# A change to a kernel

A Trainium2 kernel in raw Bass. Each change is traced through the code before it is run; then its result is given, and at the end why.

## The inputs

From the reference program:

~~~python
D_MODEL = 2048
BATCH = 1
SEQ = 256
DEPTH = 2
MIX_WIDTH = D_MODEL
SWA_WIDTH = MIX_WIDTH // 2
DN_WIDTH = MIX_WIDTH - SWA_WIDTH
HEAD_DIM = 64
N_Q_HEADS = SWA_WIDTH // HEAD_DIM
KV_GROUP = 8
N_KV_HEADS = N_Q_HEADS // KV_GROUP
WINDOW = 128
BLOCK = 128
ROPE_THETA = 10000.0
DN_HEAD_DIM = 128
DN_HEADS = DN_WIDTH // DN_HEAD_DIM
CONV_WIDTH = 4
CHUNK = 64
N_EXPERTS = 16
N_GROUPS = 4
EXPERTS_PER_GROUP = N_EXPERTS // N_GROUPS
TOP_K = 2
D_EXPERT = D_MODEL // 4
ALPHA = (2 * DEPTH) ** 0.25
BETA_INIT = (8 * DEPTH) ** -0.25
LN_EPS = 1e-5
RMS_EPS = 1e-6
SWA_KV_DIM = N_KV_HEADS * HEAD_DIM
DN_QKV_DIM = 3 * DN_WIDTH
PROJ_SIZES = (SWA_WIDTH, SWA_KV_DIM, SWA_KV_DIM, DN_QKV_DIM, DN_WIDTH, DN_HEADS, DN_HEADS)
PROJ_DIM = sum(PROJ_SIZES)
kernel_name = "hymba_swa_sink_gdn_grouped_moe_deepnorm"
_drawn_inputs = setup_inputs
def setup_inputs(seed: int = 0) -> dict:
    key = jax.random.key(seed)
    ks = jax.random.split(key, 20)
    f32 = jnp.float32
    def nrm(k, shape, scale):
        return jax.random.normal(k, shape, f32) * scale
    x = nrm(ks[0], (BATCH, SEQ, D_MODEL), 1.0)
    positions = jnp.broadcast_to(jnp.arange(SEQ, dtype=jnp.int32), (BATCH, SEQ))
    w_in = nrm(ks[1], (DEPTH, D_MODEL, PROJ_DIM), D_MODEL ** -0.5)
    attn_sinks = nrm(ks[2], (DEPTH, N_Q_HEADS), 0.5)
    conv_w = nrm(ks[3], (DEPTH, CONV_WIDTH, DN_QKV_DIM), CONV_WIDTH ** -0.5)
    a_log = jnp.log(jax.random.uniform(ks[4], (DEPTH, DN_HEADS), f32, 1.0, 16.0))
    dt = jnp.exp(jax.random.uniform(ks[5], (DEPTH, DN_HEADS), f32, math.log(1e-3), math.log(1e-1)))
    dt_bias = dt + jnp.log(-jnp.expm1(-dt))
    dn_norm_w = 1.0 + nrm(ks[6], (DEPTH, DN_HEAD_DIM), 0.02)
    w_out = nrm(ks[7], (DEPTH, MIX_WIDTH, D_MODEL), MIX_WIDTH ** -0.5 * BETA_INIT)
    ln1_g = 1.0 + nrm(ks[8], (DEPTH, D_MODEL), 0.02)
    ln1_b = nrm(ks[9], (DEPTH, D_MODEL), 0.02)
    router_w = nrm(ks[10], (D_MODEL, N_EXPERTS), D_MODEL ** -0.5)
    router_bias = nrm(ks[11], (N_EXPERTS,), 0.01)
    w_gate = nrm(ks[12], (DEPTH, N_EXPERTS, D_MODEL, D_EXPERT), D_MODEL ** -0.5)
    w_up = nrm(ks[13], (DEPTH, N_EXPERTS, D_MODEL, D_EXPERT), D_MODEL ** -0.5)
    w_down = nrm(ks[14], (DEPTH, N_EXPERTS, D_EXPERT, D_MODEL), D_EXPERT ** -0.5 * BETA_INIT)
    ln2_g = 1.0 + nrm(ks[15], (DEPTH, D_MODEL), 0.02)
    ln2_b = nrm(ks[16], (DEPTH, D_MODEL), 0.02)
    return {"x": x, "positions": positions, "w_in": w_in, "attn_sinks": attn_sinks,
            "conv_w": conv_w, "a_log": a_log, "dt_bias": dt_bias, "dn_norm_w": dn_norm_w,
            "w_out": w_out, "ln1_g": ln1_g, "ln1_b": ln1_b, "router_w": router_w,
            "router_bias": router_bias, "w_gate": w_gate, "w_up": w_up, "w_down": w_down,
            "ln2_g": ln2_g, "ln2_b": ln2_b}
def setup_inputs(seed=0):
    import zlib
    import numpy as np
    out = dict(_drawn_inputs(seed))
    spreads = {}
    factors = {'attn_sinks': 4.108, 'dn_norm_w': 3.969}
    for name, (base, spread) in spreads.items():
        noise = np.random.default_rng([zlib.crc32(name.encode()), seed]).standard_normal(out[name].shape)
        drawn = base * np.exp(spread * noise) if base else spread * noise
        out[name] = jnp.asarray(drawn.astype(out[name].dtype))
    for name, factor in factors.items():
        out[name] = (out[name] * factor).astype(out[name].dtype)
    return out
~~~

## The kernel

This version passes the check below. Parts that the changes do not touch are left out, as marked.

~~~python
import math
from contextlib import ExitStack
import numpy as np
import concourse.bass as bass
from concourse import mybir
F32 = mybir.dt.float32
F32R = mybir.dt.float32r
I32 = mybir.dt.int32
ACT = mybir.ActivationFunctionType
ALU = mybir.AluOpType
AX = mybir.AxisListType
P = 128
# ... lines 13 to 21 left out
class Signal:
    def __init__(self, sem, per):
        self.sem, self.per = sem, per
    def at(self, turn, n):
        return turn * self.per + n
class Steps:
    def __init__(self, eng, counted, turn):
        self.eng, self.counted, self.turn, self.n = eng, counted, turn, 0
# ... lines 30 to 32 left out
    def sync(self):
        self.eng.wait_ge(self.counted.sem, self.counted.at(self.turn, self.n))
# ... lines 35 to 37 left out
    def close(self):
        if self.counted.per != self.n:
            raise ValueError(f"{self.counted.sem.name} takes {self.n} steps a turn, not {self.counted.per}")
# ... lines 41 to 45 left out
def trunk(nc, x_in, positions, w_in, attn_sinks, conv_w, a_log, dt_bias, dn_norm_w, w_out, ln1_g, ln1_b,
# ... lines 47 to 58 left out
    n_exp = router_w.shape[1]
    F = w_gate.shape[3]
    FC = F // P
    EPG = n_exp // N_GROUPS
    EXTRA = 2 * T // SLOTS
    TURNS = n_exp + EXTRA
    assert n_exp % 2 == 0 and EXTRA % 2 == 0
    ALPHA = float((2 * depth) ** 0.25)
    HALF = n_dn // 2
    PANEL = 512
    PIECE = 4 * PANEL
    assert (T, NT, KC, HALF * P, FC) == (2 * P, 2, 16, PANEL, 4) and n_kv == 2 and dk == P
    off_kv = q_dim
    off_dn = q_dim + 2 * kv_dim
    off_z = off_dn + 3 * dn_dim
    off_ab = off_z + dn_dim
    assert 2 * n_dn == 16 and n_exp == 16
    IN_PANELS = [("kv", off_kv), ("q", 0), ("q", PANEL)]
    IN_PANELS += [("dn", off_dn + which * dn_dim + half * PANEL) for half in range(2) for which in range(3)]
    IN_PANELS += [("z", off_z), ("z", off_z + PANEL)]
    N_IN = len(IN_PANELS)
    N_OUT = D // PANEL
    MIX_PIECES = 4 * (N_IN - 1 + N_OUT)
    FAST = [1, 2, 3, 4, 5, 6, 7, 8, 9, 10, 13]
    N_FAST = len(FAST)
    HW = PANEL // 2
    PLAIN = [i for i in range(N_IN + N_OUT) if i not in FAST]
    ORDER = [(i, j) for i in range(1, N_IN) for j in range(4)]
    ORDER += [(i, j) for i in (N_IN, N_IN + 1) for j in range(2)]
    ORDER += [(i, j) for j in (2, 3) for i in (N_IN, N_IN + 1)]
    ORDER += [(i, j) for i in (N_IN + 2, N_IN + 3) for j in range(4)]
    assert len(ORDER) == MIX_PIECES
    SCATTER_BANKS = [4, 5, 6, 7, 1, 3, 4, 1]
    GATHER_BANKS = [0, 1, 3, 0]
    DOWN_ORDER = [1, 2, 3, 0]
    PART_BANKS = [4, 7]
    POOL_FINAL = [(0, 1024, 1536), (0, 1536, 2048), (1, 1792, 2048)]
    DVE_FINAL = [(0, 0, 512), (0, 512, 1024), (1, 0, 512), (1, 512, 1024), (1, 1024, 1536), (1, 1536, 1792)]
    NORM_BANKS = [4, 6, 7, 5]
    XT_BANKS = [[0, 1, 2, 3, 4, 5, 6, 7], [0, 1, 6, 7, 2, 3, 0, 1]]
    PAIR_OF_BANKS = {0: (0, 4), 11: (2, 3), 12: (0, 1), 14: (2, 3)}
    FAST_BANKS = {1: (1, 2, 3, 6), 13: (2, 3, 0, 1)}
    FAST_BANKS.update({i: (0, 1, 2, 3) for i in range(2, 11)})
    PRODUCTS = [("P1", 0, 0), ("P2", 1, 0), ("P6", 1, 1), ("P5", 2, 0), ("P7", 2, 1), ("P4", 3, 1), ("P3", 3, 0)]
    FIRST_IN_BANK = ("P1", "P2", "P5", "P4")
    TURNED = list(range(3, 9))
    SWAPPED = ("P5", "P7", "P4", "P3")
    EXP_SLOTS = 12
    PAIR_PIECES = 24
    EXTRA_SLOTS, FIRST = 4, 5
# ... lines 109 to 116 stand in the diff
    lead_last = {home: g for g, home in LEAD_HOME.items()}
    for g in range(LEAD + FIRST, LEAD_PIECES):
        late = g >= LEAD_PIECES - EXP_SLOTS
        usable = [home for home in range(LEAD + FIRST) if 3 * late <= home < LEAD or (LEAD <= home < LEAD + 2 and g < PAIR_PIECES + 16 and lead_last[home] < PAIR_PIECES)]
        LEAD_HOME[g] = min(usable, key=lambda home: lead_last[home])
        lead_last[LEAD_HOME[g]] = g
    LEAD_USES = [sum(home == s for home in LEAD_HOME.values()) for s in range(LEAD + FIRST)]
    assert all(uses <= 2 * LEAD_PAIRS for uses in LEAD_USES)
    PAIR_COUNTED = PAIR_PIECES - 2
    assert MIX_PIECES % RING == 0 and PAIR_PIECES == 2 * EXP_SLOTS
    MIX_USES = MIX_PIECES // RING
    GATHER_TURNS = ((0, 1), (2,), (3,), ())
    LEVELS = P.bit_length() - 1
    N_FLAGS = 3 * n_exp
    AB_AT, TAPS_AT, COLS_AT = T, T + 64, T + 64 + 12 * n_dn
    assert COLS_AT + 2 * depth * KC <= PANEL
    ctx = ExitStack()
    with ctx:
        def sb(name, shape, dt=F32):
            return ctx.enter_context(nc.sbuf_tensor(name, shape, dt))
        def signal(name, per):
            return Signal(ctx.enter_context(nc.semaphore(name)), per)
        ring = sb("ring", [P, RING + 2, PIECE])
        x_nat = sb("x_nat", [P, NT, D])
        x_t = sb("x_t", [P, KC * T])
        xT = x_t[:, :].rearrange("p (c t) -> p c t", c=KC)
        spare = ring[:, RING:RING + 2, :].rearrange("p r n -> p (r n)")
        def combined(m, which):
            at = (m % 2) * 6 * HW + which * 2 * HW
            return spare[:, at:at + 2 * HW].rearrange("p (a n) -> p a n", a=2)
        mix_acc = sb("mix_acc", [P, KC * T])
        mixT = mix_acc[:, :].rearrange("p (c t) -> p c t", c=KC)
        acc = mix_acc[:, :].rearrange("p (t d) -> p t d", t=NT)
        region_a = sb("region_a", [P, 7168])
        region_a_at = nc.sbuf_base - 4 * 7168
        probs = region_a[:, 0:6144].rearrange("p (h k) -> p h k", h=n_q)
        def dn_mat(i):
            return region_a[:, i * 1024:(i + 1) * 1024].rearrange("p (t h c) -> p t h c", t=NT, h=HALF)
        decay, l_t, a_t = (dn_mat(i) for i in range(3))
        inv_t = dn_mat(4)
        BLK = P // 2
        blocks = [slice(0, BLK), slice(BLK, P)]
        def dn_blocks(at):
            return region_a[:, at:at + 512].rearrange("p (t h c) -> p t h c", t=NT, h=HALF)
        inv_c, invt_c, masked = dn_blocks(3072), dn_blocks(3584), dn_blocks(5120)
        act_n = region_a[:, 0:PANEL]
        hid_n = region_a[:, PANEL:2 * PANEL]
        hid_t = region_a[:, 2 * PANEL:3 * PANEL].rearrange("p (f s) -> p f s", f=FC)
# ... lines 165 to 169 left out
        assert 1792 + 2 * D + NT * P <= 6144
        region_bq = sb("region_b", [P, 4 * PIECE])
        region_b, conv_sq = region_bq[:, 0:3 * PIECE], region_bq[:, 3 * PIECE:]
        kv_w = region_b[:, PIECE:PIECE + KC * 2 * kv_dim].rearrange("p (k n) -> p k n", k=KC)
        assert PIECE + KC * 2 * kv_dim <= 6144
# ... lines 175 to 243 left out
        before = sb("before", [P, EPG, EPG])
# ... lines 245 to 263 left out
        w_fold = w_rout[:, :, n_exp:2 * n_exp]
        ln1_cols = sb("ln1_cols", [P, 2, depth, KC])
        fold_parts = sb("fold_parts", [P, 2, n_exp])
        beta_w = sb("beta_w", [P, n_exp])
        sinks = sb("sinks", [P, n_q])
        a_log_b = sb("a_log_b", [P, n_dn])
        dt_b = sb("dt_b", [P, n_dn])
        dn_w = small(P)
        taps_nat = small(P, rows=4 * 3 * n_dn)
        taps = small(4 * 3 * n_dn)
        mx = small(NT, n_q)
        sink_e = small(NT, n_q)
        row_sum = small(NT, n_q)
        gates = small(10, NT, n_dn)
        g_nat = small(NT, n_dn)
        beta = small(NT, n_dn)
        gc = small(3, n_dn)
        gfac = small(4, n_dn)
        gate_rows = small(2, 64)
        gate_rows_t = small(P)
        rms = small(4, HALF)
        stats = sb("stats", [P, NT, D // PANEL, 6])
        mean_var = sb("mean_var", [P, NT, 2])
        ln2_cols = sb("ln2_cols", [P, 2, depth, KC])
        ln2_rows = region_b[0:2 * depth * KC, 0:P]
        ln_s = sb("ln_s", [P, 3, NT])
        r = sb("r", [P, 10, NT, n_exp])
        cmp_a = sb("cmp_a", [P, NT * N_GROUPS, EPG, EPG])
        cmp_b = sb("cmp_b", [P, NT * N_GROUPS, EPG, EPG])
        gr = sb("gr", [P, 3, NT, N_GROUPS])
        cum = sb("cum", [P, 2, N_FLAGS])
        flags = sb("flags", [P, N_FLAGS])
        ext = sb("ext", [P, 3, EXTRA])
        slot_of = sb("slot_of", [P, NT, TURNS + 2])
        gate_of = sb("gate_of", [P, NT, TURNS + 2])
        pairs_f = sb("pairs_f", [P, 1])
        pairs = sb("pairs", [P, depth + 1], I32)
        last_pairs = sb("last_pairs", [P, depth], I32)
        pair_n = sb("pair_n", [P, 1], I32)
        extra_n = sb("extra_n", [P, depth], I32)
        extra_e = sb("extra_e", [P, EXTRA + 2], I32)
        bank = [ctx.enter_context(nc.psum_tensor(f"bank{i}", [P, PANEL], F32)) for i in range(8)]
        consts = signal("consts", 0)
        pool_steps = signal("pool_steps", 0)
        rout_loaded = signal("rout_loaded", 0)
        x_loaded = [signal(f"x_loaded{t}", 0) for t in range(NT)]
        pos_loaded = signal("pos_loaded", 0)
        rope_act = signal("rope_act", 0)
        rope_dve = signal("rope_dve", 0)
# ... lines 313 to 319 stand in the diff
        combined_ready = signal("combined_ready", 4 * 4 * N_FAST)
        combined_free = signal("combined_free", 4 * N_FAST)
        fast_done = signal("fast_done", 4 * N_FAST)
        fast_copied = signal("fast_copied", N_FAST)
        fast_read = signal("fast_read", 3 * N_FAST)
        extra_landed = [signal(f"extra_landed{i}", LEAD_USES[EXP_SLOTS + i]) for i in range(EXTRA_SLOTS)]
        first_landed = [signal(f"first_landed{i}", LEAD_USES[LEAD + i]) for i in range(FIRST)]
        layer_open = signal("layer_open", 4)
        layer_open_dve = signal("layer_open_dve", 4)
        small_loaded = signal("small_loaded", 96)
        taps_done = signal("taps_done", 1)
        ln1_loaded = signal("ln1_loaded", 32)
        affine_loaded = signal("affine_loaded", 32)
        xt_done = signal("xt_done", 16)
        xt_act = signal("xt_act", 10)
        xt_dve = signal("xt_dve", 6)
        router_step = signal("router_step", 4)
        PARTS_READY, FOLDED, GAMMA_READ, RAW_LOGITS = 1, 2, 3, 4
        proj_done = signal("proj_done", 2 * len(PLAIN))
        proj_read = signal("proj_read", 4)
        z_read = signal("z_read", 2)
        ab_part_done = signal("ab_part_done", 1)
        ab_part_read = signal("ab_part_read", 1)
        ab_done = signal("ab_done", 1)
        ab_act = signal("ab_act", 3)
        ab_dve = signal("ab_dve", 2)
        g_ready = signal("g_ready", 1)
        roped = signal("roped", 3)
        tq_done = signal("tq_done", 5)
        tq_read = signal("tq_read", 5)
        score_done = signal("score_done", n_q)
        score_read = signal("score_read", n_q)
        max_ready = signal("max_ready", 1)
        exp_done = signal("exp_done", 1)
        probs_ready = signal("probs_ready", 2)
        pt_done = signal("pt_done", n_q)
        pt_read = signal("pt_read", n_q)
        pv_done = signal("pv_done", n_q)
        pv_read = signal("pv_read", n_q // 2)
        conv_ready = signal("conv_ready", 12)
        silu_done = signal("silu_done", 12)
        square_ready = signal("square_ready", 8)
        ss_done = signal("ss_done", 2)
        norm_sqrt = signal("norm_sqrt", 2)
        norm_inverted = signal("norm_inverted", 2)
        norm_spread = signal("norm_spread", 8)
        normed = signal("normed", 8)
        gc_done = signal("gc_done", 1)
        gc_dve = signal("gc_dve", 1)
# ... lines 369 to 452 left out
        exp_slot = [big_home[n // 2][:, n % 2 * PIECE:(n % 2 + 1) * PIECE] for n in range(EXP_SLOTS)]
# ... lines 454 to 460 left out
        lead_landed = landed + extra_landed + first_landed
# ... lines 462 to 571 left out
        def _(sp):
# ... lines 573 to 585 left out
            def load(n, counted, src):
                if n >= RING:
                    sp.wait_ge(ring_free.sem, counted + (EXP_SLOTS + n + 1 - RING))
# ... lines 589 to 605 left out
            def first_pair(counted, experts, l):
                for n in (19, 8):
                    sp.wait_ge(ring_free.sem, counted + (EXP_SLOTS + 52 - 55))
# ... lines 609 to 623 left out
            def wait_user(user, counted, ended):
                user_pair, user_n = user // PAIR_PIECES, user % PAIR_PIECES
                if user_n < PAIR_COUNTED:
                    sp.wait_ge(ring_free.sem, counted + (EXP_SLOTS + user_pair * PAIR_COUNTED + user_n + 1))
# ... lines 628 to 633 left out
            def big_piece(m, experts):
                le = experts[m % 2]
                w = (big_gate_v, big_up_v, big_down_v)[m // 4]
                sp.dma_start(big_home[m % BIG_HOMES], w[bass.ds(le, 1), :, m % 4 // 2, :].rearrange("a p f -> (a p) f"))\
                    .then_inc(landed[2 * (m % BIG_HOMES)].sem, 16)
            def wait_big_user(m, counted, ended):
                if m >= BIG_HOMES:
                    sp.wait_ge(ring_free.sem, counted + (EXP_SLOTS + 4 * ((m - BIG_HOMES) // 2 + 1)))
                elif m < BIG_HOMES - 2:
                    sp.wait_ge(ring_free.sem, counted + (EXP_SLOTS - PAIR_COUNTED + 4 * ((m + BIG_HOMES) // 2 + 1)))
                else:
                    sp.wait_ge(down_done.sem, ended * 4 + 4)
            def expert_pair(counted, ended, experts):
                for m in range(BIG_PIECES):
                    wait_big_user(m, counted, ended)
                    big_piece(m, experts)
            def last_expert_pair(counted, ended, experts):
                for n in range(PAIR_PIECES):
                    if n >= EXP_SLOTS:
# ... lines 653 to 655 left out
                    expert_piece(n, experts, (exp_slot[n % EXP_SLOTS], landed[n % EXP_SLOTS]), True)
            for l in range(depth):
                pairs0 = sp.value_load(pairs[0:1, bass.ds(l, 1)], min_val=l * n_exp // 2,
                                       max_val=depth * TURNS // 2) if l else 0
                first = sp.snap(l * (MIX_PIECES - 1) + pairs0 * PAIR_COUNTED) if l else 0
                def row(a):
                    return a[bass.ds(l, 1)].rearrange("a n -> (a n)").partition_broadcast(P)
                if l:
                    sp.wait_ge(ring_free.sem, first + (EXP_SLOTS - 6))
                    for j in range(4):
                        load_kv(l, j)
                for n, (i, j) in enumerate(ORDER):
                    if i < N_IN:
                        c0 = IN_PANELS[i][1]
                        load(n, first, w_in_v[bass.ds(l, 1), :, 4 * j:4 * j + 4, c0:c0 + PANEL]
                             .rearrange("a p k n -> (a p) k n"))
                    else:
                        c0 = (i - N_IN) * PANEL
                        load(n, first, w_out_v[bass.ds(l, 1), :, 4 * j:4 * j + 4, c0:c0 + PANEL]
                             .rearrange("a p k n -> (a p) k n"))
                    if (i, j) == (1, 3):
                        sp.wait_ge(layer_open.sem, layer_open.at(l, 4))
                        sp.sem_inc(open_seen.sem, 1)
                        sp.dma_start(w_ab[:, :, :], w_in_v[bass.ds(l, 1), :, :, off_ab - 16:off_ab + 16]
                                     .rearrange("a p k n -> (a p) k n")).then_inc(small_loaded.sem, 16)
                        sp.dma_start(taps_nat[:, :], conv_w[bass.ds(l, 1)].rearrange("a w (c p) -> (a w c) p", p=P))\
                            .then_inc(small_loaded.sem, 16)
                        if l == 0:
                            sp.dma_start(b_rout[:, :], router_bias.partition_broadcast(P)).then_inc(rout_loaded.sem, 16)
                            sp.dma_start(w_rout[:, :, 0:n_exp], router_w.rearrange("(p k) e -> p k e", p=P))\
                                .then_inc(rout_loaded.sem, 16)
                        else:
                            sp.dma_start(w_rout[:, :, 0:n_exp], router_w.rearrange("(p k) e -> p k e", p=P))\
                                .then_inc(rout_loaded.sem, 16)
                        if l == 0:
                            for w, a in enumerate((ln1_g, ln1_b)):
                                sp.dma_start(ln1_cols[:, w], a.rearrange("l (p k) -> p l k", p=P))\
                                    .then_inc(rout_loaded.sem, 16)
                        for dst, src in ((sinks, attn_sinks), (a_log_b, a_log), (dt_b, dt_bias), (dn_w, dn_norm_w)):
                            sp.dma_start(dst[:, :], row(src)).then_inc(small_loaded.sem, 16)
                    if i == N_IN + 3:
                        early = (l * n_exp, l * n_exp + 1)
                        if j == 0:
                            sp.wait_ge(to_done.sem, to_done.at(l, 4))
                            sp.dma_start(ln1_par[:, 0, :], row(ln1_g)).then_inc(ln1_loaded.sem, 16)
                            sp.dma_start(ln1_par[:, 1, :], row(ln1_b)).then_inc(ln1_loaded.sem, 16)
                        elif j == 1:
                            sp.wait_ge(o_ready.sem, o_ready.at(l, 2))
                        for m in ((), (0, 18), (), (1, 2, 12, 16, 17))[j]:
                            expert_piece(m, early, lead_home(m))
                first_e = first + (MIX_PIECES - 1)
                first_pair(first_e, (l * n_exp, l * n_exp + 1), l)
                for g in range(LEAD + FIRST, LEAD_PIECES):
                    lead_piece(g, first_e, pairs0, l)
                for m in range(BIG_PIECES):
# ... lines 711 to 721 stand in the diff
                def listed(j):
                    return [l * n_exp + sp.value_load(extra_e[0:1, bass.ds(j * 2 + i, 1)], min_val=0, max_val=n_exp - 1)
                            for i in range(2)]
                with sp.If(more > 0):
                    with sp.Fori(0, more) as j:
                        expert_pair(first_e + (n_exp // 2 - 1 + j) * PAIR_COUNTED, pairs0 + (n_exp // 2 - 2 + j), listed(j))
                last_expert_pair(first_e + (n_exp // 2 - 1 + more) * PAIR_COUNTED, pairs0 + (n_exp // 2 - 2 + more),
                                 listed(more))
                sp.wait_ge(down_done.sem, pairs0 * 4 + 8)
                sp.dma_start(ln_par[:, 0, :], row(ln2_g)).then_inc(affine_loaded.sem, 16)
                sp.dma_start(ln_par[:, 1, :], row(ln2_b)).then_inc(affine_loaded.sem, 16)
            def store(t, lo, hi):
                sp.dma_start(out[0, t * P:(t + 1) * P, lo:hi], x_nat[:, t, lo:hi]).then_inc(stored.sem, 16)
            sp.wait_ge(final_ready.sem, 2)
            store(0, 0, 1024)
            sp.wait_ge(final_added.sem, 2)
            store(0, 1024, 2048)
            sp.wait_ge(final_ready.sem, 4)
            store(1, 0, 1024)
            sp.wait_ge(final_ready.sem, 6)
            sp.wait_ge(final_added.sem, 3)
            store(1, 1024, 2048)
            sp.wait_ge(stored.sem, 16 * 4)
        @block.tensor
        def _(pe):
            pe.wait_ge(consts.sem, 1)
            def transposes(g, src, dst):
                for j in range(4):
                    last = pe.transpose(dst[:, j * P:(j + 1) * P], src(j), ident[:, :])
                return last
            def spin(b, n):
                for _ in range(n):
                    pe.matmul(bank[b][:, 0:192], ident[:, :], win_mask[:, 0:192], start=True, stop=True)
            def turn_x(g, rnd, dst):
                t, c = g // 4, 4 * (g % 4)
                transposes(g, lambda j: x_nat[:, t, (c + j) * P:(c + j + 1) * P], dst).then_inc(xt_done.sem, 1)
            for l in range(depth):
                pairs0 = pairs1 if l else 0
                def arrived(n):
                    pe.wait_ge(mix_landed[n % RING].sem, mix_landed[n % RING].at(l, 16 * (n // RING + 1)))
                def turn_tile(t):
                    for g in range(4 * t, 4 * t + 4):
                        opened = (layer_open, layer_open_dve)[g % 4 // 2]
                        pe.wait_ge(opened.sem, opened.at(l, 2 * t + g % 2 + 1))
                        turn_x(g, 0, bank[XT_BANKS[0][g]])
                turn_tile(0)
                owed = [0]
                def settle(m):
                    if owed[0]:
# ... lines 771 to 948 left out
                assert not owed_units
# ... lines 950 to 1038 left out
                for half in range(2):
# ... lines 1040 to 1126 left out
                    assert not left or left[0][0] > 10
# ... lines 1128 to 1210 left out
                def gather(q, b, turn):
                    if turn == 0:
# ... lines 1213 to 1220 left out
                                          start=(t == 0), stop=(t == NT - 1))
                    m.then_inc(gather_done.sem, 1)
                def scatter(i, pieces, frees=0):
                    for n in pieces:
                        t, c = n // 4, n % 4
                        if n >= 6:
                            pe.wait_ge(scat_added.sem, scat_added.at(i + l, 1 if n == 6 else 5))
                        m = pe.matmul(bank[SCATTER_BANKS[n]][:, :], scat[:, t, :], y_hi[:, c * PANEL:(c + 1) * PANEL],
                                      start=True, stop=False)
                        if frees and n == pieces[0]:
                            m.then_inc(ring_free.sem, frees)
                        pe.matmul(bank[SCATTER_BANKS[n]][:, :], scat[:, t, :], y_lo[:, c * PANEL:(c + 1) * PANEL],
                                  start=False, stop=True).then_inc(scat_put.sem, 1)
                spin(6, 4)
                def residual(t, c):
                    return pe.matmul(bank[4 * t + c][:, :], ident[:, :], acc[:, t, c * PANEL:(c + 1) * PANEL],
                                     start=True, stop=False)
                def column_out(q, m):
                    c = DOWN_ORDER[m]
                    cols = slice(c * PANEL, (c + 1) * PANEL)
                    pe.wait_ge(y_ready.sem, (q + (l + 1)) * 4 + (m + 1))
                    for t in range(NT):
                        if t and m == 3:
                            residual(1, c)
                        hi = pe.matmul(bank[4 * t + c][:, :], scat[:, t, :], y_hi[:, cols], start=m < 3, stop=False)
                        if t == 0 and m < 2:
                            hi.then_inc(ring_free.sem, 2)
                        pe.matmul(bank[4 * t + c][:, :], scat[:, t, :], y_lo[:, cols], start=False, stop=True)\
                            .then_inc(scat_put.sem, 1)
                def down_by_column(q, here, weights):
                    for m, c in enumerate(DOWN_ORDER):
                        n = 16 + 2 * m
                        if m == 1:
                            pe.wait_ge(scat_ready.sem, q + (l + 2))
                            pe.wait_ge(scat_added.sem, scat_added.at(q + l, 8))
                            residual(0, DOWN_ORDER[3]).then_inc(ring_free.sem, 2)
                        here(n)
                        here(n + 1)
                        pe.wait_ge(scat_added.sem, scat_added.at(q + l, c + 1 if c else 7))
                        for f in range(FC):
                            if m == 3 and f == 2:
                                column_out(q, 2)
                            for e in range(2):
                                rows = slice(e * SLOTS, (e + 1) * SLOTS)
                                mm = pe.matmul(bank[4 + c][rows, :], hid_t[:, f, rows],
                                               weights(n + e)[:, f * PANEL:(f + 1) * PANEL],
                                               start=(f == 0), stop=(f == FC - 1))
                        mm.then_inc(down_done.sem, 1)
# ... lines 1269 to 1278 stand in the diff
                            return lead_home(turn * PAIR_PIECES + n)[0]
                        if last:
# ... lines 1281 to 1287 stand in the diff
                            return
                        if turn == LEAD_PAIRS:
                            home = n % EXP_SLOTS
                            use = n // EXP_SLOTS + 1
                        else:
                            g = turn * PAIR_PIECES + n
                            home, use = LEAD_HOME[g], len(lead_before(g)) + 1
                        if home < EXP_SLOTS and home % 2 == 0:
                            pe.wait_ge(landed[home].sem, (uses + use) * 16)
                        else:
                            pe.wait_ge(lead_landed[home].sem, lead_landed[home].at(l, use + 2 * LEAD_PAIRS * (turn == LEAD_PAIRS)) * 16)
                    if not first:
                        pe.wait_ge(scat_ready.sem, q + (l + 1))
                        pe.wait_ge(scat_added.sem, scat_added.at(q + (l - 1), 8))
                    pe.wait_ge(pick2_ready.sem, q + (l + 1))
                    for w in range(2):
                        if w and not first:
                            pe.wait_ge(y_ready.sem, (q + (l + 1)) * 4)
                            scatter(q, range(2), frees=2)
                        for j in range(4):
                            n = 8 * w + 2 * j
                            if w == 0:
                                for b in GATHER_TURNS[j]:
                                    gather(q, b, turn)
                            here(n)
                            here(n + 1)
                            if w == 0:
                                pe.wait_ge(gather_read.sem, gather_read.at(q, j + 1))
                            for kk in range(4):
                                k = 4 * j + kk
                                for e in range(2):
                                    rows = slice(e * SLOTS, (e + 1) * SLOTS)
                                    m = pe.matmul(bank[2 + w][rows, :],
                                                  xg_half[k // 8][:, k % 8 * P + rows.start:k % 8 * P + rows.stop],
                                                  weights(n + e)[:, kk * PANEL:(kk + 1) * PANEL],
                                                  start=(k == 0), stop=(k == KC - 1))
                                    if first and k == 0 and w == 1 and e == 0:
                                        m.then_inc(ring_free.sem, 2)
                            m.then_inc(*((ring_free.sem, 2) if j < 3 else (gateup_done.sem, 1)))
                    pe.wait_ge(scat_ready.sem, q + (l + 1))
                    for t in range(NT):
                        m = pe.transpose(bank[0][:, t * P:(t + 1) * P], pick2[:, t, :], ident[:, :])
                        if t == 0:
                            m.then_inc(ring_free.sem, 2)
                    for t in range(NT):
                        m = pe.matmul(bank[0][:, NT * P:NT * P + 2], pick2[:, t, :], gate_col[:, t, :],
                                      start=(t == 0), stop=(t == NT - 1))
                    if first:
                        m.then_inc(scat_put.sem, 8)
                    if first:
                        pe.wait_ge(y_ready.sem, (q + (l + 1)) * 4)
                    else:
                        scatter(q, range(2, 5))
                    pe.wait_ge(hid_ready.sem, q + 1)
                    if not first:
                        scatter(q, [5])
                    for f in range(FC):
                        m = pe.transpose(bank[2][:, f * P:(f + 1) * P], hid_n[:, f * P:(f + 1) * P], ident[:, :])
                    m.then_inc(hidt_done.sem, 1)
                    if not first:
                        scatter(q, [6, 7])
                    pe.wait_ge(hidt_read.sem, q + 1)
                    if last:
                        down_by_column(q, here, weights)
                        return
                    for f in range(FC):
                        n = 16 + 2 * f
                        here(n)
                        here(n + 1)
                        for c in DOWN_ORDER:
                            if f == 0:
                                pe.wait_ge(scat_added.sem, scat_added.at(q + l, c + 1 if c else 7))
                            for e in range(2):
                                rows = slice(e * SLOTS, (e + 1) * SLOTS)
                                m = pe.matmul(bank[4 + c][rows, :], hid_t[:, f, rows],
                                              weights(n + e)[:, c * PANEL:(c + 1) * PANEL],
                                              start=(f == 0), stop=(f == FC - 1))
                            if f == FC - 1:
                                m.then_inc(down_done.sem, 1)
                        if f < FC - 1:
                            m.then_inc(ring_free.sem, 2)
                    if turn == LEAD_PAIRS - 1:
                        pe.wait_ge(scat_added.sem, scat_added.at(q + l, 8))
                        for home in range(EXP_SLOTS):
                            pe.sem_inc(landed[home].sem, 16 * (2 * LEAD_PAIRS - LEAD_USES[home]))
                pair_turn(pairs0, turn=0)
                pe.wait_ge(moe_open.sem, l + 1)
                pairs1 = pe.value_load(pairs[0:1, bass.ds(l + 1, 1)], min_val=n_exp // 2, max_val=depth * TURNS // 2)
# ... lines 1376 to 1384 stand in the diff
        def _(act):
            act.wait_ge(consts.sem, 1)
            def take_x(layer, t, groups=(0, 1)):
                for g in [4 * t + i for i in groups]:
                    act.wait_ge(xt_done.sem, xt_done.at(layer, g + 1))
                    src = bank[XT_BANKS[0][g]]
                    if layer == 0:
                        m = act.activation(xT[:, g % 4 * 4:g % 4 * 4 + 4, t * P:(t + 1) * P],
                                           src[:, :].rearrange("p (c t) -> p c t", c=4), ACT.Copy)
                    else:
                        for j in range(4):
                            c = g % 4 * 4 + j
                            m = act.activation(xT[:, c, t * P:(t + 1) * P], src[:, j * P:(j + 1) * P], ACT.Identity,
                                               scale=ln2_cols[:, 0, layer - 1, c:c + 1],
                                               bias=ln2_cols[:, 1, layer - 1, c:c + 1])
                    m.then_inc(xt_act.sem, 1)
            for t in range(NT):
                act.wait_ge(x_loaded[t].sem, 16)
                act.sem_inc(layer_open.sem, 2)
                act.sem_inc(layer_open_dve.sem, 2)
                take_x(0, t)
            for l in range(depth):
                s = Steps(act, act_steps, l)
                def read_x(g, rnd, src):
                    t, c = g // 4, 4 * (g % 4)
                    act.wait_ge(xt_done.sem, xt_done.at(l, 8 * rnd + g + 1))
                    act.activation(xT[:, c:c + 4, t * P:(t + 1) * P],
                                   src[:, :].rearrange("p (c t) -> p c t", c=4), ACT.Copy).then_inc(xt_act.sem, 1)
                if l == 0:
                    act.wait_ge(rope_dve.sem, 1)
                    act.activation(sin_t[:, :, :], ang[:, 1], ACT.Sin).then_inc(rope_act.sem, 1)
                    act.activation(cos_t[:, :, :], ang[:, 2], ACT.Sin).then_inc(rope_act.sem, 1)
                def copy_first(f):
                    act.wait_ge(fast_done.sem, fast_done.at(l, 4 * f + 1))
                    if f or l:
                        act.wait_ge(fast_read.sem, fast_read.at(l, 3 * f - 2))
                    act.activation(first_product[:, :], bank[FAST_BANKS[FAST[f]][0]][:, 0:HW], ACT.Copy)\
                        .then_inc(fast_copied.sem, 1)
                def read_q(g):
                    act.wait_ge(tq_done.sem, tq_done.at(l, g + 2))
                    act.activation(q_t[:, g // 2 * 4:g // 2 * 4 + 4, g % 2 * P:(g % 2 + 1) * P],
                                   bank[(6, 7, 5, 6)[g]][:, :].rearrange("p (c t) -> p c t", c=4), ACT.Copy)\
                        .then_inc(tq_read.sem, 1)
                act.wait_ge(tq_done.sem, tq_done.at(l, 1))
                act.activation(k_t[:, :, :].rearrange("p v t -> p (v t)"), bank[5][:, :], ACT.Copy)\
                    .then_inc(tq_read.sem, 1)
                copy_first(0)
                act.wait_ge(consts.sem, 2)
# ... lines 1433 to 1568 left out
                pairs0 = pairs1 if l else 0
# ... lines 1570 to 1574 left out
                gather_out(pairs0)
                act.wait_ge(moe_open.sem, l + 1)
                pairs1 = act.value_load(pairs[0:1, bass.ds(l + 1, 1)], min_val=n_exp // 2, max_val=depth * TURNS // 2)
                def pair_turn(q, last, first=False):
                    if first:
                        act.wait_ge(route_ready.sem, l + 1)
                    act.wait_ge(gateup_done.sem, q * 2 + 1)
                    act.activation(act_n, bank[2][:, :], ACT.Silu).then_inc(silu_ready.sem, 1)
                    act.wait_ge(hidt_done.sem, q + 1)
                    act.activation(hid_t[:, :, :].rearrange("p f s -> p (f s)"), bank[2][:, :], ACT.Copy)\
                        .then_inc(hidt_read.sem, 1)
                    act.wait_ge(scat_put.sem, scat_put.at(q + l, 8))
                    for e in range(2):
                        rows = slice(e * SLOTS, (e + 1) * SLOTS)
                        act.activation(slot_gate[rows, :], bank[0][rows, NT * P + e:NT * P + e + 1], ACT.Copy)
                    act.activation(scat_rows[:, :], bank[0][:, 0:NT * P], ACT.Copy).then_inc(scat_ready.sem, 1)
                    act.wait_ge(scat_ready.sem, q + (l + 2))
                    for n, c in enumerate(DOWN_ORDER):
                        act.wait_ge(down_done.sem, q * 4 + (n + 1))
                        act.activation(y_hi[:, c * PANEL:(c + 1) * PANEL], bank[4 + c][:, :], ACT.Copy,
                                       scale=slot_gate[:, 0:1]).then_inc(hi_ready.sem, 1)
                    if not last:
                        gather_out(q + 1)
                last_pair = act.value_load(last_pairs[0:1, bass.ds(l, 1)], min_val=n_exp // 2 - 1,
                                           max_val=depth * TURNS // 2)
                pair_turn(pairs0, False, first=True)
                with act.Fori(pairs0 + 1, last_pair) as q:
                    pair_turn(act.snap(q * 1), False)
                pair_turn(last_pair, True)
# ... lines 1604 to 1628 left out
        def _(dve):
            tt, ts, stt = dve.tensor_tensor, dve.tensor_scalar, dve.scalar_tensor_tensor
            dve.sem_inc(ring_free.sem, EXP_SLOTS)
# ... lines 1632 to 1647 left out
            for l in range(depth):
# ... lines 1649 to 2203 left out
                pairs0 = pairs1 if l else 0
# ... lines 2205 to 2227 left out
                def pair_turn(pair, q, first=False, second=False, last=False):
                    if not first:
                        add_scattered(q, range(2), begin=second)
                    dve.wait_ge(gateup_done.sem, q * 2 + 2)
                    dve.wait_ge(silu_ready.sem, q + 1)
                    tt(hid_n.rearrange("p (f q) -> p q f", f=FC), bank[3][:, :].rearrange("p (q f) -> p q f", f=FC),
                       act_n.rearrange("p (q f) -> p q f", f=FC), ALU.mult).then_inc(hid_ready.sem, 1)
                    if first:
                        dve.wait_ge(scat_put.sem, scat_put.at(q + l, 8))
                        dve.sem_inc(scat_added.sem, 8)
                    else:
                        add_scattered(q, range(2, 8), begin=second)
                    pick_gates(pair * 2 + 2)
                    pick_pair(pair * 2 + 2).then_inc(pick2_ready.sem, 1)
                    for n, c in enumerate(DOWN_ORDER):
                        if last and n == 3:
                            column_stats(2)
                        dve.wait_ge(hi_ready.sem, q * 4 + (n + 1))
                        cols = slice(c * PANEL, (c + 1) * PANEL)
                        stt(out=y_lo[:, cols], in0=bank[4 + c][:, :], scalar=slot_gate[:, 0:1], in1=y_hi[:, cols],
                            op0=ALU.mult, op1=ALU.subtract).then_inc(y_ready.sem, 1)
                        if last and n in (1, 2):
                            column_stats(n - 1)
                pair_turn(0, pairs0, first=True)
                pair_turn(1, dve.snap(pairs0 + 1) if l else 1, second=True)
                with dve.Fori(2, last_of) as pair:
                    pair_turn(pair, dve.snap(pairs0 + pair))
                pair_turn(last_of, dve.snap(pairs0 + last_of), last=True)
# ... lines 2256 to 2330 left out
~~~

## The check

Each version is built for the chip and then run in the instruction-level simulator with its race detector on. The run must end, and the outputs must be finite and agree with the reference within bounds. A version can fail by a data race, a semaphore race, a deadlock, NaN or inf, wrong values, a read of memory that it has not written, or a refusal by the build. The simulator fills memory that was never written with NaN and refuses most reads of bytes that still belong to an earlier tile.

## Change 1, to the kernel above

~~~diff
--- before.py
+++ after.py
@@ -109,8 +109,9 @@
     LEAD = EXP_SLOTS + EXTRA_SLOTS
     LEAD_SLOTS = list(range(1, 8)) + list(range(9, LEAD - 1)) + [0, 8, LEAD - 1]
     BIG_HOMES, BIG_PIECES = EXP_SLOTS // 2, PAIR_PIECES // 2
-    LEAD_PAIRS = 4
+    LEAD_PAIRS = 6
     LEAD_PIECES = LEAD_PAIRS * PAIR_PIECES
+    assert LEAD_PAIRS + 2 == n_exp // 2
     FIRST_ONCE = (11, 13, 14, 15, 7)
     LEAD_HOME = {g: LEAD + i for i, g in enumerate(FIRST_ONCE)}
     LEAD_HOME.update(zip([g for g in range(LEAD + FIRST) if g not in FIRST_ONCE], LEAD_SLOTS))
@@ -313,7 +314,7 @@
         rope_steps = signal("rope_steps", 0)
         affine_steps = signal("affine_steps", 2 * NT)
         ring_free = signal("ring_free", 0)
-        landed = [signal(f"landed{i}", 10 * (i % 2)) for i in range(EXP_SLOTS)]
+        landed = [signal(f"landed{i}", (2 * LEAD_PAIRS + 2) * (i % 2)) for i in range(EXP_SLOTS)]
         mix_landed = [signal(f"mix_landed{i}", 16 * MIX_USES) for i in range(RING)]
         kv_landed = [signal(f"kv_landed{i}", 16) for i in range(4)]
         sums_ready = signal("sums_ready", 4)
@@ -711,11 +712,8 @@
                     if m < BIG_HOMES:
                         wait_user(max(lead_last[2 * m], lead_last[2 * m + 1]), first_e, pairs0)
                     else:
-                        wait_big_user(m, first_e + 4 * PAIR_COUNTED, pairs0 + 3)
-                    big_piece(m, (l * n_exp + 8, l * n_exp + 9))
-                with sp.Fori(0, n_exp // 2 - 6) as e:
-                    expert_pair(first_e + 5 * PAIR_COUNTED + e * PAIR_COUNTED, pairs0 + 4 + e,
-                                (l * n_exp + 10 + e * 2, l * n_exp + 11 + e * 2))
+                        wait_big_user(m, first_e + LEAD_PAIRS * PAIR_COUNTED, pairs0 + LEAD_PAIRS - 1)
+                    big_piece(m, (l * n_exp + 2 * LEAD_PAIRS, l * n_exp + 2 * LEAD_PAIRS + 1))
                 sp.wait_ge(route_ready.sem, l + 1)
                 sp.sem_inc(route_seen.sem, 1)
                 more = sp.value_load(extra_n[0:1, bass.ds(l, 1)], min_val=0, max_val=EXTRA // 2)
@@ -1269,10 +1267,10 @@
                         if m in (1, 2):
                             column_out(q, m - 1)
                     column_out(q, 3)
-                def pair_turn(q, turn=4, last=False):
+                def pair_turn(q, turn=LEAD_PAIRS, last=False):
                     first = turn == 0
                     uses = q * 2 if turn == LEAD_PAIRS else pairs0 * 2
-                    if l or turn == 4:
+                    if l or turn == LEAD_PAIRS:
                         uses = pe.snap(uses)
                     def weights(n):
                         if turn < LEAD_PAIRS:
@@ -1281,7 +1279,7 @@
                             return exp_slot[n % EXP_SLOTS]
                         return big_home[(n // 4 * 2 + n % 2) % BIG_HOMES][:, n // 2 % 2 * PIECE:(n // 2 % 2 + 1) * PIECE]
                     def here(n):
-                        if turn == 4 and not last:
+                        if turn == LEAD_PAIRS and not last:
                             if n // 2 % 2 == 0:
                                 m = n // 4 * 2 + n % 2
                                 pe.wait_ge(landed[2 * (m % BIG_HOMES)].sem, (uses + (m // BIG_HOMES + 1)) * 16)
@@ -1376,9 +1374,9 @@
                 last_pair = pe.value_load(last_pairs[0:1, bass.ds(l, 1)], min_val=n_exp // 2 - 1,
                                           max_val=depth * TURNS // 2)
                 pair_turn(pe.snap(pairs0 + 1) if l else 1, turn=1)
-                for turn in (2, 3):
+                for turn in range(2, LEAD_PAIRS):
                     pair_turn(pe.snap(pairs0 + turn) if l else turn, turn=turn)
-                with pe.Fori(pairs0 + 4, last_pair) as q:
+                with pe.Fori(pairs0 + LEAD_PAIRS, last_pair) as q:
                     pair_turn(pe.snap(q * 1))
                 pair_turn(last_pair, last=True)
         @block.scalar
~~~

### Trace

1. The hunks in order.
 - `LEAD_PAIRS` goes from 4 to 6, so `LEAD_PIECES` goes from 96 to 144, with a new assert. `LEAD_HOME`, `lead_last` and `LEAD_USES` follow.
 - `landed[i]` gets the per-layer count `(2 * LEAD_PAIRS + 2) * (i % 2)`, which is 14 for odd homes and 0 for even ones.
 - On the sync queue the first big pair moves to experts 12 and 13 with base `LEAD_PAIRS * PAIR_COUNTED`. The two-trip `expert_pair` loop goes.
 - In tensor `pair_turn`, the default turn, the snap test and the test in `here` follow `LEAD_PAIRS`.
 - The tensor program unrolls turns 2 to 5 and loops from `pairs0 + 6`.

2. Pair coverage. Before, the pairs were: lead 0 to 3, big 4, loop 5 and 6, `more` pairs from 7, then the last at 7 + more. After: lead 0 to 5, big 6, `more` pairs from 7, then the last. The assert gives 6 + 2 == 8, which is true. The big pair's experts are `l * n_exp + 12` and `+ 13`, which pair 6 had at e = 1 in the removed loop (10 + 2, 11 + 2). No pair is lost or doubled on the printed lines.

3. Does the tensor loop match? `pe.Fori(pairs0 + 6, last_pair)` with last_pair = 7 at least in layer 0 makes one trip, q = 6. Then comes `pair_turn(last_pair, last=True)`. With more = 2 it takes 6, 7, 8 and the last is 9. The scalar and vector engines still take pair 0 (vector also pair 1) separately and loop over all the rest, independent of the lead count. All three keep the same pair total.

4. The home assignment, by hand. LEAD = 16, FIRST = 5. The first 21 pieces give g0→1 through g6→7, g8→9, g9→10, g10→11, g12→12, g16→13, g17→14, g18→0, g19→8, g20→15, and the once-homes g11→16, g13→17, g14→18, g15→19, g7→20.
 From 21: 1, 2, 3, 4, 5, 6, 7, 9, 10, 11, then g31→16, g32→12, g33→17, then 13, 14, 0, 8, 15. From g39 a period of 16 begins: 1 to 7, 9 to 14, 0, 8, 15.
 Old lateness begins at 84, and (84 - 39) % 16 = 13. New lateness begins at 132, and (132 - 39) % 16 = 13. The 48 added pieces are exactly three periods and exactly two pairs, so the tail is the old tail shifted.

5. The tail: g132→8, 133→15, 134→3, 135→4, 136→5, 137→6, 138→7, 139→9, 140→10, 141→11, 142→12, 143→13. Homes 0, 1, 2 end at 116, 119, 120. Homes 16 and 17 still stop at g31 and g33, because of `g < PAIR_PIECES + 16`.
 Uses: home 1 has 0, 21, 39, 55, 71, 87, 103, 119, which is 8. Home 0 has 18, 36, 52, 68, 84, 100, 116, which is 7. None passes 12, so the assert on uses holds.

6. Does the padding of `landed` balance? `pe.sem_inc(landed[home].sem, 16 * (2 * LEAD_PAIRS - LEAD_USES[home]))` adds 16 * 5 = 80 on home 0 and 16 * 4 = 64 on home 1. Each home then stands at 12 * 16 for the layer's lead part.
 Pair 6 waits `(uses + (m // BIG_HOMES + 1)) * 16` with uses = 12 in layer 0, so 13 * 16 and 14 * 16. `big_piece` adds 16 per piece to the even semaphore, two pieces per home per pair, so the values are met exactly.
 An odd home in the last pair waits `at(l, use + 12) * 16`, so 13 and 14 times 16 in layer 0. Big pairs never increment odd semaphores. The layer total is 14, the new `per`, so layer 1 starts at 14 * 16. An even home starts layer 1 at `pairs0 * 2 * 16`. Both agree.

7. Could a big piece of pair 6 count towards a lead wait? It could if the DMA were issued while a lead use of the same home was still awaited. For m = 0 the sync queue waits for `max(lead_last[0], lead_last[1])` = 119, pair 4, n = 23. For m = 1 it waits for 134, pair 5, n = 14, where `user_n < PAIR_COUNTED` gives ring_free at first_e + 12 + 5 * 22 + 15. Increments by 2 at the tensor engine round this up to 16, attached to the matmul that ends pieces 14 and 15, and matmuls complete in program order.
 Piece 119 takes the left-out branch for n of 22 or 23. Formerly the same branch was met by 71, pair 2, n = 23. Its formula is not visible, but it is given `user_pair` computed just above it. The lead waits for a home are therefore passed before its refill is issued.
 The pad itself sits after turn 5's last `here`, and pair 6's waits follow it in the same queue, so an early landing of pair 6 cannot pass 13 * 16 without the pad.

8. Waits after the new base. m = 6 waits first_e + 132 + 12 + 4, the fourth count of pair 6, which follows `weights` for big pieces 0 and 1. m = 11 waits 4 * 3 = 12 counts. The `ended` argument, pairs0 + 5, is used only where m is 4 or 5, and those take the `wait_user` arm here.
 The next pair, 7, uses first_e + 7 * 22 and pairs0 + 6: m = 0 waits for the 16th count of pair 6, m = 4 for down_done at (pairs0 + 6) * 4 + 4. Both name pair 6, which is now the big pair. The removed loop carried no increments that anyone else awaits apart from its landed ones, counted in step 6.

9. Can the sync queue block itself? A middle piece, g = 87 (pair 3, n = 15), goes to home 1, last used by 71 in pair 2. Every user awaited is earlier than the piece being loaded, and all pieces up to it are already issued. `route_ready` and `route_seen` still come after pair 6's loads as before. The router's loads are issued back in the mix phase. No cycle closes.

10. Do homes 12 to 15 collide with other data in pairs 4 and 5? Their memory is set in left-out lines. `ln_par` is loaded after down_done reaches pairs0 * 4 + 8, the end of pair 1. That was already earlier than the old lead's pair 3, so it could not have shared bytes with homes 12 to 15. Homes 16 and 17 end in pair 1 still. The printed uses of `region_b` (`kv_w`, `ln2_rows`) belong to the mix phase or setup. The next layer's `load_kv` waits ring_free at first + 6, inside the last pair, well past pair 5.

11. Names and types. `here` for turn 4 now goes to the lead arm, g = 96 to 119, all keys of `LEAD_HOME`. With l = 0, uses is the plain integer 0, and `(uses + use) * 16` is plain. With l = 1, each lead turn snaps, which adds a few values on the tensor engine; the Trainium skill does not say how many registers there are. `lead_piece`'s body is left out, so its choice of experts for pairs 4 and 5 is not visible; it receives g and l. No SBUF, PSUM or semaphore is added.

12. Weighing. Pair order, homes, counts and both layers' semaphore bases agree, with a shift of exactly 48 pieces. The riskiest new access is big piece 0 of pair 6 overwriting homes 0 and 1, closed by `wait_user(max(lead_last[2 * m], lead_last[2 * m + 1]), first_e, pairs0)`. What remains is the left-out body of `lead_piece` and register use. The forecast is a pass.

Verdict before the run: it passes the check (chance of passing: 85 in 100).

### Result

The version passed the check. It also gave the right result on a Trainium2 chip.

## Why change 1 passed

A near version failed with a data race:

~~~text
RaceCondition: Single-core race (core 0)
READ(region_b) without proper synchronization with prior op WRITE(region_b) that updates landed1 to 256, but this READ only waited on landed1 >= 240. The prior op is SDMA packets on HWDGE queue of SP (qSPDynamicHW) engines 0,1,2,3,4,5,6,7,8,9,10,11,12,13,14,15 (#349 on engine 0).
Prior Instruction I-1836 :  SP DMACopy wait:S[ring_free]>=R[SP_tmp_1833] out=[dt.float32@region_b_set+2048:[[8192, 128], [1, 2048]]] in=[dt.float32@in_w_down_dram_set+17829888:[[8192, 128], [1, 2048]]] queue=qSPDynamicHW mode=Copy oob_is_err=True cce_op=AluOpType.bypass single_packet=False ant_dge_precooked=True  update:S[landed1]+=16
[cut]
~~~

From that version to this one:

~~~diff
--- before.py
+++ after.py
@@ -315,5 +315,5 @@
         affine_steps = signal("affine_steps", 2 * NT)
         ring_free = signal("ring_free", 0)
-        landed = [signal(f"landed{i}", 10 * (i % 2)) for i in range(EXP_SLOTS)]
+        landed = [signal(f"landed{i}", (2 * LEAD_PAIRS + 2) * (i % 2)) for i in range(EXP_SLOTS)]
         mix_landed = [signal(f"mix_landed{i}", 16 * MIX_USES) for i in range(RING)]
         kv_landed = [signal(f"kv_landed{i}", 16) for i in range(4)]
~~~

The easiest thing to break was the per-layer base of the odd `landed` semaphores. In layer 0 an odd home gets its lead uses plus the pad `16 * (2 * LEAD_PAIRS - LEAD_USES[home])`, twelve units of 16. The last pair adds two more. Layer 1 therefore starts at 14 * 16 = 224, which `(2 * LEAD_PAIRS + 2) * (i % 2)` states.

The near version kept 10 there. Its layer 1 waits on `landed1` were 11 * 16 = 176, 12 * 16 = 192 and so on, and those up to 224 were already met before any layer 1 load.

The message's DMA reads `w_down` at 17829888, which is expert 17, the third of the four rows that each partition takes: layer 1, expert 1, piece 21. That is home 1's second use, so it lifts `landed1` to (14 + 2) * 16 = 256. The near version's wait for that piece is 192; a wait of 240 is what its formula gives for the fifth use, piece 71. The message does not name the reader, so the exact pair is only likely. Either wait is four units short of the use it guards.

The rule comes from the code: where `at` takes the layer as its turn, as for the odd `landed`, `per` must equal the units a layer adds. The unchanged kernel had 2 * 4 + 2 = 10.

The trace in hindsight. The forecast was right. Step 6 decided it: twelve units plus two give 14, and layer 1 starts at 14 * 16. One statement in step 7 is false: "attached to the matmul that ends pieces 14 and 15". That matmul increments `gateup_done`; the count of 16 comes from the later `pe.transpose` of `pick2` at `t == 0`, still after those reads in program order, so the closure stands. Step 3 says that the scalar and vector engines loop over all the rest; both also take the last pair separately, as `pair_turn(last_pair, True)` and `pair_turn(last_of, dve.snap(pairs0 + last_of), last=True)`, and the pair total is the same. Step 10 infers from the wait for `down_done` at `pairs0 * 4 + 8` that `ln_par` is loaded before the old lead's pair 3. The wait names the end of pair 1, but it and the two `ln_par` loads stand after `last_expert_pair` in the sync queue, so they are issued after the last pair's loads. The inference that `ln_par` could not share bytes with homes 12 to 15 therefore does not hold, though such late loads do not run into pairs 4 and 5 either. Step 7 also rested on the left-out branch of `wait_user`, step 10 on the left-out placement of homes 12 to 15, and step 11 on the left-out body of `lead_piece` and on register use. The pass settles these doubts for the tested inputs.

To carry over. When a change moves pairs between unrolled and looped code, recount what each semaphore gains per layer, pads included, and compare it with the base its second-layer waits use.
